# A change to a kernel

A Trainium2 kernel in Tile. Each change is traced through the code before it is run; then its result is given, and at the end why.

## The reference

~~~python
import jax, jax.numpy as jnp
from jax import lax
import numpy as np
D_MODEL = 1024
BATCH = 1
SEQ = 2048
DEPTH = 1
GRID_W = 64
N_HEADS = 8
N_KV_HEADS = 2
HEAD_DIM = 64
GQA_GROUP = N_HEADS // N_KV_HEADS
ATTN_WIDTH = N_HEADS * HEAD_DIM
KV_WIDTH = N_KV_HEADS * HEAD_DIM
LRU_WIDTH = D_MODEL - ATTN_WIDTH
LRU_BLOCKS = 8
LRU_BLOCK = LRU_WIDTH // LRU_BLOCKS
LRU_C = 8.0
LRU_CONV_W = 4
D_FF = 3 * D_MODEL
FFN_CONV_W = 3
Q_BLOCK = 128
ROPE_THETA = 10000.0
EPS = 1e-6
IN_WIDTH = ATTN_WIDTH + 2 * KV_WIDTH + 2 * LRU_WIDTH
kernel_name = "hymba_attn_rglru_convffn_encoder"
def rms_norm(x, g):
    xf = x.astype(jnp.float32)
    y = xf * lax.rsqrt(jnp.mean(xf * xf, axis=-1, keepdims=True) + EPS)
    return (y * g.astype(jnp.float32)).astype(x.dtype)
def depthwise_conv(x, w, b, left, right):
    y = lax.conv_general_dilated(
        x, w[:, None, :].astype(x.dtype), window_strides=(1,), padding=[(left, right)],
        dimension_numbers=("NWC", "WIO", "NWC"), feature_group_count=x.shape[-1])
    return y + b.astype(x.dtype)
def rope_1d(x, pos):
    d = x.shape[-1]
    inv_freq = 1.0 / (ROPE_THETA ** (jnp.arange(0, d, 2, dtype=jnp.float32) / d))
    ang = pos.astype(jnp.float32)[:, None] * inv_freq[None, :]
    cos = jnp.cos(ang)[None, :, None, :]
    sin = jnp.sin(ang)[None, :, None, :]
    xf = x.astype(jnp.float32)
    x1, x2 = xf[..., : d // 2], xf[..., d // 2:]
    return jnp.concatenate([x1 * cos - x2 * sin, x2 * cos + x1 * sin], axis=-1).astype(x.dtype)
def axial_rope(x, row, col):
    half = x.shape[-1] // 2
    return jnp.concatenate([rope_1d(x[..., :half], row), rope_1d(x[..., half:], col)], axis=-1)
def block_attention(q, k, v):
    B, S = q.shape[0], q.shape[1]
    nb = S // Q_BLOCK
    qg = q.reshape(B, nb, Q_BLOCK, N_KV_HEADS, GQA_GROUP, HEAD_DIM).transpose(1, 0, 2, 3, 4, 5)
    def one_block(qb):
        s = jnp.einsum("bqkgd,bskd->bkgqs", qb, k).astype(jnp.float32)
        p = jax.nn.softmax(s, axis=-1).astype(v.dtype)
        return jnp.einsum("bkgqs,bskd->bqkgd", p, v)
    o = lax.map(one_block, qg)
    return o.transpose(1, 0, 2, 3, 4, 5).reshape(B, S, ATTN_WIDTH)
def _linear_combine(left, right):
    a1, b1 = left
    a2, b2 = right
    return a1 * a2, a2 * b1 + b2
def rg_lru(xc, wa, ba, wx, bx, lam, reverse):
    B, S, _ = xc.shape
    xf = xc.astype(jnp.float32)
    xb = xf.reshape(B, S, LRU_BLOCKS, LRU_BLOCK)
    r = jax.nn.sigmoid(jnp.einsum("bshi,hij->bshj", xb, wa.astype(jnp.float32)) + ba.astype(jnp.float32))
    i = jax.nn.sigmoid(jnp.einsum("bshi,hij->bshj", xb, wx.astype(jnp.float32)) + bx.astype(jnp.float32))
    r = r.reshape(B, S, LRU_WIDTH)
    i = i.reshape(B, S, LRU_WIDTH)
    log_a = LRU_C * r * jax.nn.log_sigmoid(lam.astype(jnp.float32))
    a = jnp.exp(log_a)
    mult = jnp.sqrt(-jnp.expm1(2.0 * log_a))
    start = S - 1 if reverse else 0
    mult = jnp.where((jnp.arange(S) == start)[None, :, None], 1.0, mult)
    b = mult * i * xf
    _, h = lax.associative_scan(_linear_combine, (a, b), reverse=reverse, axis=1)
    return h
def setup_inputs(seed: int = 0) -> dict:
    key = jax.random.key(seed)
    ks = jax.random.split(key, 32)
    f32 = jnp.float32
    def nrm(k, shape, scale):
        return jax.random.normal(k, shape, f32) * scale
    def gain(k, shape):
        return 1.0 + 0.02 * jax.random.normal(k, shape, f32)
    def lam_init(k):
        u = jax.random.uniform(k, (DEPTH, LRU_WIDTH), f32, 0.9, 0.999)
        a = u ** (1.0 / LRU_C)
        return jnp.log(a) - jnp.log1p(-a)
    L = DEPTH
    return {
        "x": jax.random.normal(ks[0], (BATCH, SEQ, D_MODEL), f32),
        "norm1_g": gain(ks[1], (L, D_MODEL)),
        "w_in": nrm(ks[2], (L, D_MODEL, IN_WIDTH), D_MODEL ** -0.5),
        "q_norm_g": gain(ks[3], (L, HEAD_DIM)),
        "k_norm_g": gain(ks[4], (L, HEAD_DIM)),
        "lru_conv_w": nrm(ks[5], (L, LRU_CONV_W, LRU_WIDTH), LRU_CONV_W ** -0.5),
        "lru_conv_b": nrm(ks[6], (L, LRU_WIDTH), 0.01),
        "wa_f": nrm(ks[7], (L, LRU_BLOCKS, LRU_BLOCK, LRU_BLOCK), LRU_BLOCK ** -0.5),
        "ba_f": nrm(ks[8], (L, LRU_BLOCKS, LRU_BLOCK), 0.01),
        "wx_f": nrm(ks[9], (L, LRU_BLOCKS, LRU_BLOCK, LRU_BLOCK), LRU_BLOCK ** -0.5),
        "bx_f": nrm(ks[10], (L, LRU_BLOCKS, LRU_BLOCK), 0.01),
        "lam_f": lam_init(ks[11]),
        "wa_b": nrm(ks[12], (L, LRU_BLOCKS, LRU_BLOCK, LRU_BLOCK), LRU_BLOCK ** -0.5),
        "ba_b": nrm(ks[13], (L, LRU_BLOCKS, LRU_BLOCK), 0.01),
        "wx_b": nrm(ks[14], (L, LRU_BLOCKS, LRU_BLOCK, LRU_BLOCK), LRU_BLOCK ** -0.5),
        "bx_b": nrm(ks[15], (L, LRU_BLOCKS, LRU_BLOCK), 0.01),
        "lam_b": lam_init(ks[16]),
        "w_out": nrm(ks[17], (L, D_MODEL, D_MODEL), D_MODEL ** -0.5),
        "norm2_g": gain(ks[18], (L, D_MODEL)),
        "w_up": nrm(ks[19], (L, D_MODEL, 2 * D_FF), D_MODEL ** -0.5),
        "up_conv_w": nrm(ks[20], (L, FFN_CONV_W, 2 * D_FF), FFN_CONV_W ** -0.5),
        "up_conv_b": nrm(ks[21], (L, 2 * D_FF), 0.01),
        "w_down": nrm(ks[22], (L, D_FF, D_MODEL), D_FF ** -0.5),
        "final_g": gain(ks[23], (D_MODEL,)),
    }
def reference(x, norm1_g, w_in, q_norm_g, k_norm_g, lru_conv_w, lru_conv_b,
              wa_f, ba_f, wx_f, bx_f, lam_f, wa_b, ba_b, wx_b, bx_b, lam_b,
              w_out, norm2_g, w_up, up_conv_w, up_conv_b, w_down, final_g):
    B, S, _ = x.shape
    rows = S // GRID_W
    row = jnp.repeat(jnp.arange(rows, dtype=jnp.int32), GRID_W)
    col = jnp.tile(jnp.arange(GRID_W, dtype=jnp.int32), rows)
    splits = [ATTN_WIDTH, ATTN_WIDTH + KV_WIDTH, ATTN_WIDTH + 2 * KV_WIDTH,
              ATTN_WIDTH + 2 * KV_WIDTH + LRU_WIDTH]
    for l in range(DEPTH):
        h = rms_norm(x, norm1_g[l])
        z = h @ w_in[l]
        q, k, v, xr, yr = jnp.split(z, splits, axis=-1)
        q = rms_norm(q.reshape(B, S, N_HEADS, HEAD_DIM), q_norm_g[l])
        k = rms_norm(k.reshape(B, S, N_KV_HEADS, HEAD_DIM), k_norm_g[l])
        q = axial_rope(q, row, col) * (HEAD_DIM ** -0.5)
        k = axial_rope(k, row, col)
        v = v.reshape(B, S, N_KV_HEADS, HEAD_DIM)
        attn_out = block_attention(q, k, v)
        xc = depthwise_conv(xr, lru_conv_w[l], lru_conv_b[l], 2, 1)
        h_fwd = rg_lru(xc, wa_f[l], ba_f[l], wx_f[l], bx_f[l], lam_f[l], False)
        h_bwd = rg_lru(xc, wa_b[l], ba_b[l], wx_b[l], bx_b[l], lam_b[l], True)
        lru_out = ((h_fwd + h_bwd) * jax.nn.gelu(yr.astype(jnp.float32))).astype(x.dtype)
        mixed = jnp.concatenate([attn_out, lru_out], axis=-1) @ w_out[l]
        x = x + mixed
        h = rms_norm(x, norm2_g[l])
        u = depthwise_conv(h @ w_up[l], up_conv_w[l], up_conv_b[l], 1, 1)
        gate, val = jnp.split(u, 2, axis=-1)
        x = x + (jax.nn.gelu(gate) * val) @ w_down[l]
    return rms_norm(x, final_g)
_drawn_inputs = setup_inputs
def setup_inputs(seed=0):
    import zlib
    import numpy as np
    out = dict(_drawn_inputs(seed))
    spreads = {}
    factors = {'norm1_g': 4.126,
     'q_norm_g': 8.0,
     'k_norm_g': 8.0,
     'ba_f': 43.027,
     'bx_f': 40.27,
     'ba_b': 47.772,
     'bx_b': 43.629,
     'norm2_g': 11.763,
     'up_conv_b': 22.38,
     'final_g': 8.447}
    for name, (base, spread) in spreads.items():
        noise = np.random.default_rng([zlib.crc32(name.encode()), seed]).standard_normal(out[name].shape)
        drawn = base * np.exp(spread * noise) if base else spread * noise
        out[name] = __import__('jax').numpy.asarray(drawn.astype(out[name].dtype))
    for name, factor in factors.items():
        out[name] = (out[name] * factor).astype(out[name].dtype)
    return out
~~~

## The kernel

This version passes the check below. Parts that the changes do not touch are left out, as marked.

~~~python
import math
from contextlib import ExitStack
import numpy as np
import concourse.bass as bass
import concourse.tile as tile
from concourse import mybir
from concourse._compat import with_exitstack
F32 = mybir.dt.float32
F32R = mybir.dt.float32r
BF16 = mybir.dt.bfloat16
I32 = mybir.dt.int32
AF = mybir.ActivationFunctionType
# ... lines 13 to 18 left out
KT = 8
NB = 4
# ... lines 21 to 23 left out
CT = 4
# ... lines 25 to 27 left out
NU = NB * H
# ... lines 29 to 32 left out
def advance(g, n):
    for _ in range(n):
        next(g, None)
def tail_part(g, n):
    for _ in range(n):
        next(g, None)
# ... lines 39 to 42 left out
def run_all(*streams):
    live = [[g, 0, n] for g, n in streams if g is not None]
    while live:
        live.sort(key=lambda s: (s[1] + 1) / s[2])
        s = live[0]
        try:
            next(s[0])
# ... lines 50 to 52 left out
def weave(main, n, *sides):
    done = [0] * len(sides)
    for i in range(n):
        next(main, None)
        for j, (g, c, a, z) in enumerate(sides):
            due = min(c, max(0, -(-c * (i + 1 - a) // (z - a))))
            advance(g, due - done[j])
            done[j] = max(due, done[j])
    for _ in main:
        pass
@with_exitstack
def block_kernel(ctx, tc, x, g1, wqkv, wxy, qkg, rope, cw, cb, wg, bg, lam, w_out, g2,
                 w_up, ucw, ucb, w_down, gf, ident, out):
    nc = tc.nc
    ACT, DVE, POOL, PE, SP = nc.scalar, nc.vector, nc.gpsimd, nc.tensor, nc.sync
# ... lines 68 to 75 left out
    qhi_d = [dram.tile([H * HD, 512], F32R, name=f"qhi_d{c}") for c in range(NB)]
    qlo_d = [dram.tile([H * HD, 512], F32R, name=f"qlo_d{c}") for c in range(NB)]
    khi_d = [dram.tile([128, 512], F32R, name=f"khi_d{c}") for c in range(NB)]
    klo_d = [dram.tile([128, 512], F32R, name=f"klo_d{c}") for c in range(NB)]
    v_d = [dram.tile([128, 4, KV, 128], F32R, name=f"v_d{c}") for c in range(NB)]
    lru_d = [dram.tile([128, 4, S], F32, name=f"lru_d{ct}") for ct in range(CT)]
    o_d = [dram.tile([4, 128, 512], F32, name=f"o_d{c}") for c in range(NB)]
    sig_d = dram.tile([NB * 4, 2, 512], F32, name="sig_d")
    rin_d = dram.tile([NB * 4, 2, 512], F32, name="rin_d")
    last_d = dram.tile([2, 192, 512], F32, name="last_d")
    mx_d = [dram.tile([1, 512], F32R, name=f"mx_d{i}") for i in range(2)]
    x1_d = [dram.tile([4, 128, D], F32, name=f"x1_d{c}") for c in range(NB)]
# ... lines 88 to 112 left out
                PE.transpose(tp[:, r * 128:(r + 1) * 128], src[r][:, k * 128:(k + 1) * 128], idn)
            hi, lo, done = dst(k)
            if e_hi is ACT:
                ACT.activation(out=hi, in_=tp, func=AF.Copy, scale=g[:, k:k + 1])
            else:
                DVE.tensor_scalar(hi, tp, g[:, k:k + 1], None, ALU.mult)
            DVE.scalar_tensor_tensor(out=lo, in0=tp, scalar=g[:, k:k + 1], in1=f32(hi), op0=ALU.mult, op1=ALU.subtract)
            if done:
                done()
            yield
    with tc.manual_schedule():
        idn = load_const("idn", [128, 128], ident)
        g1_s = load_const("g1_s", [128, KT], g1)
        g2_s = load_const("g2_s", [128, KT], g2)
        rstd1 = const.tile([128, 16], F32, name="rstd1")
        edge = const.tile([128, 2 * KT], F32R, name="edge")
        def opener(stack, side="left"):
            def pool(name, bufs, **kw):
                return stack.enter_context(tc.tile_pool(name=name, bufs=bufs, side=side, **kw))
            return pool
        ph1 = ExitStack()
        pool = opener(ph1)
        hp = pool("hp", 9)
        xp = pool("xp", 4)
        ps_t = pool("ps_t", 2, space=PSUM)
        ps_m = pool("ps_m", 4, space=PSUM)
        phr = ExitStack()
        pool = opener(phr, "right")
        ps_g = pool("ps_g", 2, space=PSUM)
        lw = pool("l_w", 1)
        xrp = pool("l_xr", 6)
        t1 = pool("l_t1", 1)
        t2p = pool("l_t2", 2)
        rawp = pool("b_raw", 2)
        phy = ExitStack()
        wyp = opener(phy, "right")("b_wy", 1)
        xt, hT = {}, {}
        def load_x(b):
            xt[b] = []
            for r in range(4):
                t = xp.tile([128, D], F32, tag="x", name="x_t")
                dma(out=t, in_=x[(b * 4 + r) * 128:(b * 4 + r + 1) * 128, :])
                xt[b].append(t)
        def prep(b, first, eng):
            for r0 in (0, 2):
                if first:
                    ss = t2p.tile([128, 2], F32, tag="ss", name="ss")
                    for r in (r0, r0 + 1):
                        junk = t2p.tile([128, D], BF16, tag="gy", name="junk")
                        ACT.activation(out=junk, in_=xt[b][r], func=AF.Square, accum_out=ss[:, r - r0:r - r0 + 1])
                        yield
                    y = rsqrt(t2p, ss, 2, 1.0 / D, "r2")
                    DVE.tensor_copy(rstd1[:, b * 4 + r0:b * 4 + r0 + 2], y)
                for r in (r0, r0 + 1):
                    y = rstd1[:, b * 4 + r:b * 4 + r + 1]
                    if eng is ACT:
                        ACT.activation(out=xt[b][r], in_=xt[b][r], func=AF.Copy, scale=y)
                    else:
                        eng.tensor_scalar(xt[b][r], xt[b][r], y, 1.0, ALU.mult, ALU.mult)
                    yield
        def trans(b, after, e_hi):
            hT[b] = []
            def dst(k):
                p = hpx[-1] if b % 2 == 0 and k < 3 else hp
                hi = p.tile([128, 512], F32R, tag="hi", name="h_hi")
                lo = p.tile([128, 512], F32R, tag="lo", name="h_lo")
                hT[b].append((hi, lo))
                return hi, lo, None
            yield from transposed_split(ps_t, xt.pop(b), g1_s, dst, e_hi)
            if after is not None:
                load_x(after)
        def products(n, mm, done, tg=None, ahead=2):
            if tg is None:
                for i in range(n):
                    for k in range(KT):
                        mm(i, k)
                        if k % 2 and k < KT - 1:
                            yield
                    done(i)
                    yield
# ... lines 193 to 199 stand in the diff
                        if i == n - 1:
                            next(tg, None)
                        yield
            for _ in tg:
                pass
            for i in range(n):
                mm(i, KT - 2)
                mm(i, KT - 1)
                done(i)
                yield
        wg_s = lw.tile([128, 4, CT, 128], F32, name="wg_s")
        bg_s = lw.tile([128, 4, CT], F32, name="bg_s")
        cw_s = lw.tile([128, CT, 4], F32, name="cw_s")
        cb_s = lw.tile([128, CT], F32, name="cb_s")
        lam_s = lw.tile([128, 2 * CT], F32, name="lam_s")
        w8 = lw.tile([128, 2 * CT], F32, name="w8")
        w8n = lw.tile([128, 2 * CT], F32, name="w8n")
        st = lw.tile([128, CT], F32, name="st")
        def decay():
            a1 = t1.tile([128, 2 * CT], F32, name="la")
            y = t1.tile([128, 2 * CT], F32, name="ly")
            z = t1.tile([128, 2 * CT], F32, name="lz")
            q = t1.tile([128, 2 * CT], F32, name="lq")
            DVE.tensor_scalar(a1, lam_s, -1.0, None, ALU.mult)
            DVE.tensor_tensor(out=a1, in0=a1, in1=lam_s, op=ALU.min)
            ACT.activation(out=y, in_=a1, func=AF.Exp)
            DVE.tensor_scalar(z, y, 2.0, None, ALU.add)
            DVE.reciprocal(out=z, in_=z)
            DVE.tensor_tensor(out=z, in0=z, in1=y, op=ALU.mult)
            DVE.tensor_tensor(out=q, in0=z, in1=z, op=ALU.mult)
            DVE.tensor_scalar(y, q, 1.0 / 17, 1.0 / 15, ALU.mult, ALU.add)
            for c in (13, 11, 9, 7, 5, 3, 1):
                DVE.tensor_tensor(out=y, in0=y, in1=q, op=ALU.mult)
                DVE.tensor_scalar(y, y, 1.0 / c, None, ALU.add)
            DVE.tensor_tensor(out=y, in0=y, in1=z, op=ALU.mult)
            DVE.tensor_scalar(a1, lam_s, -1.0, 0.0, ALU.mult, ALU.max)
            DVE.scalar_tensor_tensor(out=y, in0=y, scalar=2.0, in1=a1, op0=ALU.mult, op1=ALU.add)
            DVE.tensor_scalar(w8, y, 8.0, None, ALU.mult)
            DVE.tensor_scalar(w8n, y, -8.0, None, ALU.mult)
        xr = {}
        def lru(s, e, b):
            n = e - s
            o = s - 512 * b + 4
            for c0 in range(0, CT, 2):
                rt, it, us, xcs = {}, {}, {}, {}
                both = [(ct, dr) for ct in (c0, c0 + 1) for dr in range(2)]
                def conv(ct):
                    xc = xcs[ct] = t1.tile([128, 512], F32, tag=f"xc{ct % 2}", name="xc")
                    src = lambda j: xr[b, ct][:, o + j - 2:o + j - 2 + n]
                    POOL.tensor_scalar(xc[:, 0:n], src(0), cw_s[:, ct, 0:1], cb_s[:, ct:ct + 1], ALU.mult, ALU.add)
                    for j in range(1, 4):
                        DVE.scalar_tensor_tensor(out=xc[:, 0:n], in0=src(j), scalar=cw_s[:, ct, j:j + 1],
                                                 in1=xc[:, 0:n], op0=ALU.mult, op1=ALU.add)
                def gate(ct, g):
                    ps = ps_g.tile([128, 512], F32, tag="pg", name="pg")
                    PE.matmul(ps[:, 0:n], lhsT=wg_s[:, g, ct, :], rhs=xcs[ct][:, 0:n], start=True, stop=True)
                    d = t1.tile([128, 512], F32, tag=f"g{g}{ct % 2}", name="gate")
                    ACT.activation(out=d[:, 0:n], in_=ps[:, 0:n], func=AF.Sigmoid, bias=bg_s[:, g, ct:ct + 1])
                    return d
                def decays(ct, dr):
                    r = rt[ct, dr] = gate(ct, 2 * dr)
                    w = dr * CT + ct
                    u = us[ct, dr] = t1.tile([128, 512], F32, tag=f"u{dr}{ct % 2}", name="u")
                    ACT.activation(out=u[:, 0:n], in_=r[:, 0:n], func=AF.Tanh, scale=w8[:, w:w + 1])
                def inputs(ct, dr):
                    d = it[ct, dr] = gate(ct, 2 * dr + 1)
                    POOL.tensor_tensor(out=d[:, 0:n], in0=d[:, 0:n], in1=xcs[ct][:, 0:n], op=ALU.mult)
                def powers(ct, dr):
                    r, u, w = rt[ct, dr], us[ct, dr], dr * CT + ct
                    ACT.activation(out=r[:, 0:n], in_=r[:, 0:n], func=AF.Exp, scale=w8n[:, w:w + 1])
                    sq = t2p.tile([128, 512], F32, tag="sq", name="sq")
                    DVE.tensor_tensor(out=sq[:, 0:n], in0=r[:, 0:n], in1=r[:, 0:n], op=ALU.mult)
                    DVE.scalar_tensor_tensor(out=u[:, 0:n], in0=sq[:, 0:n], scalar=1.0, in1=u[:, 0:n],
                                             op0=ALU.add, op1=ALU.mult)
                def store(ct, dr):
                    u, i = us[ct, dr], it[ct, dr]
                    if dr == 0 and s == 0:
                        DVE.memset(u[:, 0:1], 1.0)
                    if dr == 1 and e == S:
                        DVE.memset(u[:, n - 1:n], 1.0)
                    DVE.tensor_tensor(out=i[:, 0:n], in0=i[:, 0:n], in1=u[:, 0:n], op=ALU.mult)
                    if dr == 0:
                        hf = t2p.tile([128, 512], F32, tag="hf", name="hf")
                        DVE.tensor_tensor_scan(out=hf[:, 0:n], data0=rt[ct, 0][:, 0:n], data1=i[:, 0:n],
                                               initial=0.0 if s == 0 else st[:, ct:ct + 1],
                                               op0=ALU.mult, op1=ALU.add)
                        if e < S:
                            DVE.tensor_copy(st[:, ct:ct + 1], hf[:, n - 1:n])
                        dma(out=lru_d[ct][:, 2, s:e], in_=hf[:, 0:n])
                    else:
                        dma(out=lru_d[ct][:, 0, s:e], in_=rt[ct, 1][:, 0:n])
                        dma(out=lru_d[ct][:, 1, s:e], in_=i[:, 0:n])
# ... lines 292 to 297 stand in the diff
                    inputs(*q)
                    yield
                for q in (0, 2):
# ... lines 301 to 307 stand in the diff
                for q in (0, 2):
                    store(*both[q])
                    store(*both[q + 1])
                    yield
        pieces = {0: [(0, 510)], 1: [(510, 1022)], 2: [(1022, 1534)], 3: [(1534, 1790), (1790, 2048)]}
        def lru_of(b):
            for s, e in pieces[b]:
                yield from lru(s, e, b)
        phx = ExitStack()
        pool = opener(phx)
        wxp = pool("b_wx", 1)
        hpx = [pool("b_hx", 3)]
        gyp = pool("b_gy", 4)
        wx = {}
        def load_w(ct, e_hi=POOL, e_lo=POOL):
            raw = rawp.tile([128, KT, 128], F32, tag="raw", name="raw")
            dma(out=raw, in_=wxy[ct])
            wp = wxp if ct < CT else wyp
            hi = wp.tile([128, KT, 128], F32R, name=f"wx_hi{ct}")
            lo = wp.tile([128, KT, 128], F32R, name=f"wx_lo{ct}")
            split(hi, lo, raw, e_hi, e_lo)
            wx[ct] = hi, lo
        def project(b, ct0):
            ps = {}
            def mm(i, k):
                if i not in ps:
                    ps[i] = ps_m.tile([128, 512], F32, tag="pm", name="pm")
                w_hi, w_lo = wx[ct0 + i]
                hi, lo = hT[b][k]
                for n, (lh, rh) in enumerate(((w_hi, hi), (w_hi, lo), (w_lo, hi))):
                    PE.matmul(ps[i], lhsT=lh[:, k, :], rhs=rh, start=k == 0 and n == 0, stop=k == KT - 1 and n == 2)
            return ps, mm
        def emit_xr(b, tg, ahead=2):
            ps, mm = project(b, 0)
            def done(ct):
                t = xrp.tile([128, 517], F32, tag="xr", name="xr")
                xr[b, ct] = t
                if b == 0:
                    POOL.memset(t[:, 0:4], 0.0)
                else:
                    POOL.tensor_scalar(t[:, 0:4], xr[b - 1, ct][:, 512:516], 1.0, 1.0, ALU.mult, ALU.mult)
                if b == NB - 1:
                    POOL.memset(t[:, 516:517], 0.0)
                ACT.activation(out=t[:, 4:516], in_=ps[ct], func=AF.Copy)
            yield from products(CT, mm, done, tg, ahead)
        def emit_yr(b):
            ps, mm = project(b, CT)
            gy = {}
            def gelu(ct, src):
                ACT.activation(out=gy[ct], in_=src, func=AF.Gelu_apprx_tanh)
                dma(out=lru_d[ct][:, 3, b * 512:(b + 1) * 512], in_=gy[ct])
            def done(ct):
                if b < NB - 1:
                    gy[ct] = gyp.tile([128, 512], F32, tag="gy", name="gy")
                    DVE.tensor_copy(gy[ct], ps[ct])
                    if ct == CT - 1:
                        for c in range(CT):
                            gelu(c, gy[c])
                elif ct % 2:
                    for c in (ct - 1, ct):
                        gy[c] = t2p.tile([128, 512], F32, tag="gy", name="gy")
                        gelu(c, ps[c])
            yield from products(CT, mm, done)
        load_x(0)
        load_w(0, POOL, POOL)
        load_w(1, POOL, POOL)
        for t, src in ((cw_s, cw), (cb_s, cb), (lam_s, lam), (bg_s, bg)):
            dma(out=t, in_=src)
        run_all((prep(0, True, DVE), 8))
        load_w(2, ACT, DVE)
        load_w(3, ACT, DVE)
        dma(out=wg_s, in_=wg)
        for ct in range(CT, 2 * CT):
            load_w(ct)
        decay()
        run_all((emit_xr(0, trans(0, 1, ACT)), 16))
        for b in range(NB - 1):
# ... lines 385 to 391 stand in the diff
        wq_lo = wqp.tile([128, KT, 512], F32R, name="wq_lo")
        def load_wq():
            for k in range(0, KT, 2):
                raw = rawp.tile([128, 2, 512], F32, tag="raw", name="raw")
                dma(out=raw, in_=wqkv[:, k:k + 2, 0:512])
# ... lines 397 to 403 stand in the diff
            pool = opener(ph)
            wp = pool("a_w", 1)
            s1 = pool("a_s1", 1)
            sp_ = pool("a_s", 2)
            zps = [pool("a_z", 4)]
            phz = ExitStack()
            phh = ExitStack()
            qkg_s = wp.tile([128, 2, HD], F32, name="qkg_s")
            dma(out=qkg_s, in_=qkg)
            DVE.tensor_scalar(qkg_s[:, 0, :], qkg_s[:, 0, :], HD ** -0.5, None, ALU.mult)
            wk_hi = wp.tile([128, KT, 256], F32R, name="wk_hi")
            wk_lo = wp.tile([128, KT, 256], F32R, name="wk_lo")
            for k0 in range(0, KT, 4):
                raw = rawp.tile([128, 4, 256], F32, tag="raw", name="raw")
                dma(out=raw, in_=wqkv[:, k0:k0 + 4, 512:768])
                split(wk_hi[:, k0:k0 + 4, :], wk_lo[:, k0:k0 + 4, :], raw, ACT, DVE)
            def tables(b):
                cs = s1.tile([128, 2, 4, HD], F32, tag="cs", name="cs")
                dma(out=cs, in_=rope[:, :, b * 4:b * 4 + 4, :])
                tab = s1.tile([128, 2, 2, 4, HD], F32, tag="tab", name="tab")
                for i in range(2):
                    gcos = qkg_s[:, i:i + 1, :].to_broadcast([128, 4, HD])
                    POOL.tensor_tensor(out=tab[:, i, 0], in0=cs[:, 0], in1=gcos, op=ALU.mult)
                    for o in range(2):
                        gs = qkg_s[:, i:i + 1, 32 * (1 - o):32 * (1 - o) + 32].to_broadcast([128, 4, 32])
                        POOL.tensor_tensor(out=tab[:, i, 1, :, 32 * o:32 * o + 32],
                                           in0=cs[:, 1, :, 32 * o:32 * o + 32], in1=gs, op=ALU.mult)
                return tab
            def rope_rows(z, y, tab, i, nh):
                DVE.tensor_tensor(out=z, in0=z, in1=y.to_broadcast([128, nh, HD]), op=ALU.mult)
                t2 = sp_.tile([128, nh, HD], F32, tag="sq", name="t2")
                zs = z.rearrange("p h (o d) -> p h o d", o=2)[:, :, ::-1, :]
                sin = tab[1].rearrange("p (u o d) -> p u o d", u=1, o=2)
                cos = tab[0].rearrange("p (u d) -> p u d", u=1)
                POOL.tensor_tensor(out=t2.rearrange("p h (o d) -> p h o d", o=2), in0=zs,
                                   in1=sin.to_broadcast([128, nh, 2, 32]), op=ALU.mult)
                DVE.tensor_tensor(out=z, in0=z, in1=cos.to_broadcast([128, nh, HD]), op=ALU.mult)
                DVE.tensor_tensor(out=z, in0=z, in1=t2, op=ALU.add)
            zq_t, zk_t = {}, {}
            def kv_proj(b, tg=None):
                zk_t[b] = s1.tile([128, 4, 128], F32, tag="zk", name="zk_s")
                ssk = sp_.tile([128, 8], F32, tag="ssk", name="ssk")
                vhl = s1.tile([128, 4, KV, 128], F32R, tag="vhl", name="vhl")
                ps = {}
                def mm(r, k):
                    if r not in ps:
                        ps[r] = (ps_k or ps_m).tile([128, 512], F32, tag="pm", name="zk")[:, 0:256]
                    hi, lo = hT[b][k]
                    for n, (lh, rh) in enumerate(((hi, wk_hi), (hi, wk_lo), (lo, wk_hi))):
                        PE.matmul(ps[r], lhsT=lh[:, r * 128:(r + 1) * 128], rhs=rh[:, k, :],
                                  start=k == 0 and n == 0, stop=k == KT - 1 and n == 2)
                def done(r):
                    sq = sp_.tile([128, 512], F32, tag="sq", name="sq")
                    ACT.activation(out=sq[:, 0:128], in_=ps[r][:, 0:128], func=AF.Square)
                    ACT.activation(out=zk_t[b][:, r, :], in_=ps[r][:, 0:128], func=AF.Copy)
                    vps = ps[r][:, 128:256].rearrange("p (g d) -> p g d", d=HD)
                    ACT.activation(out=vhl[:, r, :, 64:128], in_=vps, func=AF.Copy)
                    DVE.tensor_reduce(out=ssk[:, r * 2:r * 2 + 2],
                                      in_=sq[:, 0:128].rearrange("p (h d) -> p h d", d=HD), axis=AX.X, op=ALU.add)
                    DVE.tensor_tensor(out=vhl[:, r, :, 0:64], in0=vps, in1=f32(vhl[:, r, :, 64:128]), op=ALU.subtract)
                    if r == 3:
                        dma(out=v_d[b], in_=vhl)
                        zk_t[b, "y"] = rsqrt(sp_, ssk, 8, 1.0 / HD, "r8")
                yield from products(4, mm, done, tg)
            def to_dram(zs, hi_d, lo_d):
                tp = ps_t.tile([128, 512], F32, tag="tp", name="tz")
                for r in range(4):
                    PE.transpose(tp[:, r * 128:(r + 1) * 128], zs[r], idn)
                th = sp_.tile([128, 512], F32R, tag="th", name="th")
                tl = sp_.tile([128, 512], F32R, tag="tl", name="tl")
                split(th, tl, tp, ACT, DVE)
                dma(out=hi_d, in_=th)
                dma(out=lo_d, in_=tl)
            def k_rope(b, tab):
                z = zk_t[b].rearrange("p r (h d) -> p (r h) d", d=HD)
                DVE.tensor_tensor(out=z, in0=z, in1=zk_t[b, "y"].rearrange("p (h o) -> p h o", o=1).to_broadcast([128, 8, HD]),
                                  op=ALU.mult)
                t2 = sp_.tile([128, 4, KV, HD], F32, tag="sq", name="t2")
                z4 = zk_t[b].rearrange("p r (h d) -> p r h d", d=HD)
                for o in range(2):
                    sin = tab[:, 1, 1, :, 32 * o:32 * o + 32].rearrange("p r (u d) -> p r u d", u=1)
                    DVE.tensor_tensor(out=t2[:, :, :, 32 * o:32 * o + 32], in0=z4[:, :, :, 32 * (1 - o):32 * (1 - o) + 32],
                                      in1=sin.to_broadcast([128, 4, KV, 32]), op=ALU.mult)
                cos = tab[:, 1, 0].rearrange("p r (u d) -> p r u d", u=1)
                DVE.tensor_tensor(out=z4, in0=z4, in1=cos.to_broadcast([128, 4, KV, HD]), op=ALU.mult)
                DVE.tensor_tensor(out=z4, in0=z4, in1=t2, op=ALU.add)
                yield
            def k_out(b):
                to_dram([zk_t[b][:, r, :] for r in range(4)], khi_d[b], klo_d[b])
                yield
            def q_proj(b, tg=None):
                ssq = sp_.tile([128, 32], F32, tag="ssq", name="ssq")
                zq_t[b] = []
                ps = {}
                def mm(r, k):
                    if r not in ps:
                        ps[r] = ps_m.tile([128, 512], F32, tag="pm", name="zq")
                    hi, lo = hT[b][k]
                    for n, (lh, rh) in enumerate(((hi, wq_hi), (hi, wq_lo), (lo, wq_hi))):
                        PE.matmul(ps[r], lhsT=lh[:, r * 128:(r + 1) * 128], rhs=rh[:, k, :],
                                  start=k == 0 and n == 0, stop=k == KT - 1 and n == 2)
                def done(r):
                    sq = sp_.tile([128, 512], F32, tag="sq", name="sq")
                    ACT.activation(out=sq, in_=ps[r], func=AF.Square)
                    z = zps[1 - b % 2].tile([128, 512], F32, tag="zq", name="zq_s")
                    ACT.activation(out=z, in_=ps[r], func=AF.Copy)
                    DVE.tensor_reduce(out=ssq[:, r * 8:r * 8 + 8], in_=sq.rearrange("p (h d) -> p h d", d=HD),
                                      axis=AX.X, op=ALU.add)
                    zq_t[b].append(z)
                    if r % 2:
                        zq_t[b, r // 2] = rsqrt(sp_, ssq[:, r * 8 - 8:r * 8 + 8], 16, 1.0 / HD, "r16")
                yield from products(4, mm, done, tg)
            def q_post(b, tab):
                for r in range(4):
                    y = zq_t[b, r // 2].rearrange("p (r h o) -> p r h o", r=2, o=1)
                    z = zq_t[b][r].rearrange("p (h d) -> p h d", d=HD)
                    rope_rows(z, y[:, r % 2], (tab[:, 0, 0, r, :], tab[:, 0, 1, r, :]), 0, 8)
                    yield
            def q_out(b):
                for p in range(4):
                    to_dram([zq_t[b][r][:, p * 128:(p + 1) * 128] for r in range(4)],
                            qhi_d[b][p * 128:(p + 1) * 128, :], qlo_d[b][p * 128:(p + 1) * 128, :])
                    yield
            def idle(n):
                for _ in range(n):
                    yield
            tabs = {}
            def load_kv(b):
                cols = slice(b * 512, (b + 1) * 512)
                for g in range(KV):
                    dma(out=ka[g][0:64, cols], in_=khi_d[b][g * 64:(g + 1) * 64, :])
                    dma(out=ka[g][64:128, cols], in_=klo_d[b][g * 64:(g + 1) * 64, :])
# ... lines 536 to 542 stand in the diff
            rpool = opener(phk, "right")
            kvp = rpool("c_kv", 1)
            pool = opener(phz, "right")
            zps.append(pool("a_z2", 4))
            ps_k = pool("a_pk", 2, space=PSUM)
            hpx.append(opener(phh)("a_hx", 3))
            ka = [kvp.tile([128, S], F32R, name=f"ka{g}") for g in range(KV)]
            kb = [kvp.tile([65, S], F32R, name=f"kb{g}") for g in range(KV)]
            vt = kvp.tile([128, 16, KV, 130], F32R, name="vt")
            for g in range(KV):
                POOL.memset(f32(kb[g][64:65, :]), 1.0)
            POOL.memset(f32(vt[:, :, :, 128:130]), 1.0)
            for b in (2, 1):
                post = chain(k_rope(b + 1, tabs[b + 1]), q_post(b + 1, tabs[b + 1]), k_out(b + 1), idle(3), q_out(b + 1))
                run_all((q_proj(b, trans(b, b - 1, ACT)), 16), (post, 14))
                load_kv(b + 1)
                tabs[b] = tables(b)
                run_all((kv_proj(b), 16), (prep(b - 1, False, ACT), 4))
            ps_k = None
            run_all((kv_proj(0, trans(0, None, ACT)), 16), (chain(k_rope(1, tabs[1]), q_post(1, tabs[1]), k_out(1)), 6))
            load_kv(1)
            tabs[0] = tables(0)
            run_all((q_proj(0), 16), (chain(q_out(1), k_rope(0, tabs[0]), k_out(0)), 6))
            load_kv(0)
            run_all((q_post(0, tabs[0]), 4))
            run_all((q_out(0), 4))
            phh.close()
            phz.close()
        phx.close()
        ph1.close()
        phw = ExitStack()
        pool = opener(phw)
        wop = pool("d_w", 1)
        lp = pool("d_l", 2)
        mlps = {1: pool("d_ml", 1)}
        mps = {1: pool("d_m", 1)}
        wo_hi = wop.tile([128, KT, D], F32R, name="wo_hi")
        wo_lo = wop.tile([128, KT, D], F32R, name="wo_lo")
        stb = wop.tile([128, CT], F32, name="stb")
        def split_wo():
            for k in range(KT):
                raw = lp.tile([128, D], F32, tag="l", name="raw")
                dma(out=raw, in_=w_out[:, k, :])
                yield
                ACT.activation(out=wo_hi[:, k, :], in_=raw, func=AF.Copy)
                yield
                for j in range(4):
                    cols = slice(j * 256, j * 256 + 256)
                    POOL.tensor_tensor(out=wo_lo[:, k, cols], in0=raw[:, cols], in1=f32(wo_hi[:, k, cols]),
                                       op=ALU.subtract)
                    yield
        mix = {}
        ops_ = [lp]
        def mix_parts(v):
            cols = slice(v * 256, (v + 1) * 256)
            def load(ct):
                t = lp.tile([128, 4, 256], F32, tag="l", name="l")
                dma(out=t, in_=lru_d[ct][:, :, cols])
                return t
            def parts(pool, src, t):
                hi = pool.tile([128, 256], F32R, tag=f"mh{t}", name="mh")
                lo = pool.tile([128, 256], F32R, tag=f"ml{t}", name="ml")
                split(hi, lo, src, ACT, DVE)
                return hi, lo
            ld = [load(0), load(1)]
            c, half = divmod(v, 2)
            early = ops_[-1] is not lp
            if early:
                o4 = ops_[-1].tile([128, 4, 256], F32, tag="l", name="o_t")
                dma(out=o4, in_=o_d[c][:, :, half * 256:half * 256 + 256].rearrange("k p q -> p k q"))
            yield
            def lru_part(ct):
                a, bq, hf, gy = (ld[ct][:, i, :] for i in range(4))
                hb = lp.tile([128, 256], F32, tag="hb", name="hb")
                DVE.tensor_tensor_scan(out=hb[:, ::-1], data0=a[:, ::-1], data1=bq[:, ::-1],
                                       initial=0.0 if v == 2 * NB - 1 else stb[:, ct:ct + 1],
                                       op0=ALU.mult, op1=ALU.add)
                DVE.tensor_copy(stb[:, ct:ct + 1], hb[:, 0:1])
                DVE.tensor_tensor(out=hf, in0=hf, in1=hb, op=ALU.add)
                DVE.tensor_tensor(out=hf, in0=hf, in1=gy, op=ALU.mult)
# ... lines 623 to 642 left out
        with ExitStack() as ph:
# ... lines 644 to 655 left out
            order = [(c, j) for c in range(NB - 1, -1, -1) for j in range(H)]
# ... lines 657 to 804 left out
            def attention():
# ... lines 806 to 814 left out
                for m in range(8 * NU):
# ... lines 816 to 827 left out
                    for g in ends:
                        next(g, None)
# ... lines 830 to 848 left out
            run_all((att, 18), (mix_parts(2 * NB - 1), 16))
# ... lines 850 to 864 left out
        NV = 2 * NB
# ... lines 866 to 952 left out
        next(nxt)
        for v in range(NV - 1, -1, -1):
# ... lines 955 to 965 left out
            if v < NV - 1:
                next(last, None)
# ... lines 968 to 974 left out
            if v < NV - 1:
                next(last, None)
# ... lines 977 to 983 left out
            if nxt:
                next(nxt)
# ... lines 986 to 992 left out
        with ExitStack() as ph:
# ... lines 994 to 1144 left out
            for i, (h, f) in enumerate(steps):
                load_w(i + 1)
                g = up(i, 0)
                for k in range(KT):
                    next(g, None)
                    if i == 0 and k > 2:
                        next(h2_, None)
                    if k < LAG and i > 1:
                        next(dn)
# ... lines 1154 to 1171 left out
                for k in range(KT):
                    next(g, None)
                    if LAG <= k < (KT if i + 1 < len(steps) else 5) and i:
                        next(dn)
# ... lines 1176 to 1261 left out
~~~

## The check

Each version is built for the chip and then run in the instruction-level simulator with its race detector on. The run must end, and the outputs must be finite and agree with the reference within bounds. A version can fail by a data race, a semaphore race, a deadlock, NaN or inf, wrong values, a read of memory that it has not written, or a refusal by the build. The simulator fills memory that was never written with NaN and refuses most reads of bytes that still belong to an earlier tile. Tile gives a tile its slot at its first write; tiles of one tag take their slots in the order in which the code first writes them, while other ready work may be reordered; a deadlock over slots is found when the kernel is built. The race detector takes semaphore waits and drains, with what follows from them, as order. Queue order serves between TensorE's matmuls and transposes, except in the row-tile case below; on another engine it does not order a compute instruction's write after an earlier compute instruction's read, whatever the distance. It also counts as data races, when nothing orders them, two engines on one PSUM bank and 32-partition quadrant, reads included; two matmuls from different row tiles of one tiling mode into one bank and quadrant; and two Pool instructions in which different Q7 cores both read or both write the same 16 partitions, the cores being counted from each operand's start partition. A wait on an engine's compute instruction covers its earlier compute instructions. Most reads of SBUF or PSUM bytes last written under another tensor's name are refused, padding included.

## Change 1, to the kernel above

~~~diff
--- before.py
+++ after.py
@@ -193,7 +193,14 @@
                 return
             if ahead == 2:
                 advance(tg, 2)
-            for k in range(KT - 2):
+            for i, k in ((0, 0), (1, 0), (2, 0), (0, 1), (1, 1), (2, 1), (3, 0), (3, 1)):
+                mm(i, k)
+                if i % 2:
+                    yield
+                if i + k == 3:
+                    next(tg, None)
+            next(tg, None)
+            for k in range(2, KT - 2):
                 for i in range(n):
                     mm(i, k)
                     if i % 2:
@@ -292,6 +299,8 @@
                 for ct in (c0, c0 + 1):
                     conv(ct)
                     yield
+                yield
+                yield
                 for q in both:
                     decays(*q)
                     yield
@@ -301,7 +310,6 @@
                     powers(*both[q])
                     powers(*both[q + 1])
                     yield
-                yield
                 for q in both:
                     ACT.activation(out=us[q][:, 0:n], in_=us[q][:, 0:n], func=AF.Sqrt)
                 yield
@@ -385,7 +393,7 @@
             side = lru_of(b)
             tg = trans(b + 1, (2, 3, 2)[b], ACT)
             weave(emit_yr(b), 16, (prep(b + 1, True, POOL), 9, 0, 8), (side, 16, 0, 16), (tg, 3, 9, 15))
-            weave(emit_xr(b + 1, tg, 3), 16, (side, 17, 0, 16))
+            weave(emit_xr(b + 1, tg, 3), 16, (side, 18, 0, 16))
         phx.close()
         wqp = opener(phx)("a_wq", 1)
         wq_hi = wqp.tile([128, KT, 512], F32R, name="wq_hi")
@@ -397,7 +405,7 @@
                 split(wq_hi[:, k:k + 2, :], wq_lo[:, k:k + 2, :], raw, ACT, DVE)
                 yield
         tail = lru_of(NB - 1)
-        weave(emit_yr(NB - 1), 16, (tail, 32, 0, 16), (prep(2, False, POOL), 4, 4, 16), (load_wq(), 4, 1, 9))
+        weave(emit_yr(NB - 1), 16, (tail, 34, 0, 16), (prep(2, False, POOL), 4, 4, 16), (load_wq(), 4, 1, 9))
         phy.close()
         phk = ExitStack()
         with ExitStack() as ph:
@@ -536,7 +544,7 @@
                     dma(out=kb[g][0:64, cols], in_=khi_d[b][g * 64:(g + 1) * 64, :])
                 dma(out=vt[:, b * 4:(b + 1) * 4, :, 0:128], in_=v_d[b])
             ps_k = None
-            weave(q_proj(3), 16, (tail, 33, 0, 16))
+            weave(q_proj(3), 16, (tail, 35, 0, 16))
             weave(kv_proj(3), 16)
             tabs[3] = tables(3)
             phr.close()
~~~

### Trace

1. The diff, hunk by hunk.
 - Hunk 1 (`products`, `tg` branch): the k = 0 and k = 1 trips become an explicit list of eight (i, k) pairs, with `next(tg, None)` where `i + k == 3` and once after the list. The main loop starts at k = 2. It touches `ps_m` tag `pm`, `ps_t` tag `tp`, `hp`/`hpx` tags `hi` and `lo`, and `xp` tag `x`.
 - Hunk 2 (`lru`): two bare yields after the convs.
 - Hunk 3 (`lru`): one bare yield before the Sqrt group goes away.
 - Hunk 4: the side count in the `emit_xr` weave goes from 17 to 18.
 - Hunk 5: the tail count goes from 32 to 34.
 - Hunk 6: the tail count goes from 33 to 35.

2. Hunk 1, coverage. The list holds (0,0) (1,0) (2,0) (0,1) (1,1) (2,1) (3,0) (3,1), so each i in 0..3 meets k = 0 and k = 1 exactly once, k = 0 first. The callers with `tg` pass n = CT = 4 or n = 4, so no i is missed. `start=k == 0 and n == 0` still falls on each tile's first matmul, and k = 7 still carries `stop`. The four accumulations are open together, each `[128, 512]` F32 = 2048 bytes, one bank each. The Trainium skill says that the clear of `first_mm` covers only the output's bank, so the start of i = 3 after (2,1) cannot clear the bits of tiles 0 to 2.

3. Is each `hT[b][k]` present at its `mm`? `transposed_split` appends a pair through `dst(k)` and yields once per k. With `ahead == 2`, `advance(tg, 2)` gives k = 0 and 1, which is all the list reads. In the list, `next` fires at (2,1) (k = 2) and at (3,0) (k = 3), and the call after it gives k = 4. The loop then starts at k = 2 with five pairs present. Its trips k = 2, 3, 4 bring pairs 5, 6, 7; the next at k = 5 is the ninth and runs `load_x(after)`. With ahead = 3, `(tg, 3, 9, 15)` gives at i = 14 the value 3·(15-9)/6 = 3, so pairs 0 to 2 exist on entry. The list brings 3, 4, 5; trips k = 2, 3 bring 6 and 7; trip k = 4 runs the load. Later `next(tg, None)` calls return None. k = 6 and 7 are read after `for _ in tg`. No KeyError, IndexError or unwritten read follows.

4. Do the three-ahead transposes ask for slots whose readers come later in the code? `hp` has 9 slots per tag. hT[0] uses 3 of `b_hx` and 5 of `hp`. hT[1] uses 8 of `hp`: k = 0..3 are free, and k = 4 waits for hT[0][3], last read in `emit_yr(0)`. That weave is wholly written before `emit_xr(1)`, and only k = 0, 1, 2 are requested inside it. For hT[2], k = 0..2 take `b_hx`, whose hT[0] tenants are finished. k = 3 takes the one free `hp` slot, and k = 4 and up wait on hT[1], last read in `emit_yr(1)`, again already written. For hT[3], 5 slots are held by hT[2] and the requests k = 4..7 come after `emit_yr(2)`. In the later phase, `trans(2)`, `trans(1)` and `trans(0)` follow the preceding projection in full. One block's own pairs number at most 8 in `hp`, so none waits for its own block.

5. `ps_t` has 2 slots. Transpose k waits for the ACT/DVE evacuation of k-2, written earlier. Those evacuations wait only for `hi`/`lo` slots whose PE readers are earlier on PE. No circle closes with the delayed (3,0).

6. `ps_m` has 4 slots. First writes remain in the order 0, 1, 2, 3. In `emit_xr(b+1)` tile 3 waits for the yr tile 3, evacuated by `DVE.tensor_copy(gy[ct], ps[ct])` in a `done` written before. For `q_proj(2)` the earlier tenants are those of `q_proj(3)`/`kv_proj(3)`, with their `done` calls written. Moving (3,0) later only gives that evacuation more time.

7. The earlier `load_x`: it rewrites the 4 `xp` slots. Their last readers are the transposes of all eight k, and the load is reached only on the ninth resume, after the eighth. `prep(b + 1, ...)` for the new rows stands in a later weave or run. The load is still written before it.

8. Yields in `products`: the list has four odd-i items, so 4; trips k = 2..5 give 8; the last loop gives 4. The total is 16, as the `16` in the weaves and runs expects.

9. Hunks 2 and 3, yield count. Lines 292 to 299 place `decays`, yield, `inputs`, yield in one loop over `both`. Old per c0: 2 + 8 + 2 + 1 + 1 + 2 = 16, so 32 per piece, matching the old constants 16 + 17 = 33 and 32 + 33 = 65. New per c0: 2 + 2 + 8 + 2 + 1 + 2 = 17, so 34 per piece.

10. Hunk 4: does the side lose its last stores? `(side, 16, 0, 16)` plus `(side, 18, 0, 16)` gives 34 resumes. The 34th stops at the yield after the last `store(*both[q + 1])`, so every instruction has been emitted. Nothing stands after that yield in `lru` or `lru_of(b)` for one piece. The generator being left unexhausted costs nothing.

11. Hunks 5 and 6: the tail has two pieces, 68 yields. 34 + 35 = 69 covers them. At i = 15 each due value reaches its full count. Everything is written before `phr.close()`, so `st`, `xr` and the `t1` tiles are not used after their pools close, and `lru_d` is complete.

12. `xrp` has 6 slots against 8 tiles of two blocks. `xr[b+1, 2]` and `xr[b+1, 3]` need `xr[b, 0]` and `xr[b, 1]`. Their readers are conv(0) and conv(1), emitted in the first two side steps, and the halo copies in `done(0)` and `done(1)`. `xr[b+2, 0]` needs `xr[b, 2]`, read by conv(2) at side step 18, inside the `emit_xr(b + 1)` weave. All are written before they are needed.

13. The removed yield: was it a wait? `powers` has DVE write `u`, and `ACT.activation(out=us[q]...Sqrt)` reads it. A yield emits nothing. The dependence is a tile access that the framework tracks on both engines. The `xc`, gate and `u` tags have one slot, and c0 = 2 first writes them after the c0 = 0 readers in the same generator.

14. Weighing. No operand, pool size or engine changes; only the interleaving does. The riskiest new access is the read of `hT[b][1]` by (0,1), (1,1) and (2,1) with no transpose step between, closed by `advance(tg, 2)` or the three steps of the earlier weave. Next is the side count of 34, closed by the exact sum in step 10. Lines 88 to 112, which hold the head of `transposed_split`, are not printed, but they are unchanged and the visible yield is once per k. The forecast is a pass.

Verdict before the run: it passes the check (chance of passing: 95 in 100).

### Result

The version passed the check.

## Why change 1 passed

A near version produced NaN or inf:

~~~text
NonfiniteError: lru_d2_82 has 98304 nan elements, 75%
~~~

From that version to this one:

~~~diff
--- before.py
+++ after.py
@@ -406,5 +406,5 @@
                 yield
         tail = lru_of(NB - 1)
-        weave(emit_yr(NB - 1), 16, (tail, 32, 0, 16), (prep(2, False, POOL), 4, 4, 16), (load_wq(), 4, 1, 9))
+        weave(emit_yr(NB - 1), 16, (tail, 34, 0, 16), (prep(2, False, POOL), 4, 4, 16), (load_wq(), 4, 1, 9))
         phy.close()
         phk = ExitStack()
@@ -545,5 +545,5 @@
                 dma(out=vt[:, b * 4:(b + 1) * 4, :, 0:128], in_=v_d[b])
             ps_k = None
-            weave(q_proj(3), 16, (tail, 33, 0, 16))
+            weave(q_proj(3), 16, (tail, 35, 0, 16))
             weave(kv_proj(3), 16)
             tabs[3] = tables(3)
~~~

The easiest place to break is the resume budget of `tail`. `weave` resumes a side generator only as often as its count says, and code behind an unreached `yield` is never emitted. The new bare yields, less the removed one, raise each `c0` pass of `lru` from 16 yields to 17, so a piece has 34 and the two pieces of `lru_of(NB - 1)` have 68. The counts `(tail, 34, 0, 16)` and `(tail, 35, 0, 16)` give 69 resumes.

The near version kept 32 + 33 = 65. In the last pass (`c0` = 2, piece `(1790, 2048)`) the 65th resume ends after the second `powers` yield. The three steps left out are the Sqrt group and both store steps, so planes 0, 1 and 2 of `lru_d[2]` and `lru_d[3]` stay unwritten for columns 1790 to 2047. Plane 3 is written by `gelu`.

`mix_parts(2 * NB - 1)` loads `lru_d[ct][:, :, cols]` with columns 1792 to 2047, which is 128 × 4 × 256 = 131072 elements. Three planes are 98304, exactly the 75% that the message reports for `lru_d2_82`.

The rule comes from the code of `weave` and `advance`; the NaN fill of unwritten memory comes from the check. What the kernel does on a chip is not run.

The trace in hindsight. The forecast was right. Steps 9 and 11 decided it: 17 yields per `c0`, 68 for the tail, 69 resumes. Step 10 closes the one-piece side with 16 + 18 = 34. The near version's failure confirms that the tail count mattered, though step 14 ranked the read of `hT[b][1]` first and named only the side's sum, not the tail's.

Step 3 rested on left-out lines 88 to 112 for the head of `transposed_split`, as step 14 says. The pass settles that the transposed pairs are present before their matmuls and, when the kernel is built, that the reordered slot requests in `hp`, `ps_m` and `xrp` make no deadlock.

To carry over. When yields are added to or removed from a generator that `weave` resumes a fixed number of times and that nothing else resumes or drains, recount all its yields over every piece and compare them with the sum of the side counts; a shortfall silently drops the last stores.
